# A change to a kernel

A Trainium2 kernel in raw Bass. Each change is traced through the code before it is run; then its result is given, and at the end why.

## The inputs

From the reference program:

~~~python
D_MODEL = 1024
BATCH = 1
SEQ = 128
DEPTH = 2
DEC_BATCH = 1
DEC_SEQ = 128
PAST_LEN = 128
GRID_W = 64
N_HEADS = 4
QK_NOPE = 128
QK_ROPE = 64
V_DIM = 128
Q_LORA = 384
KV_LORA = 256
POOL_W = 512
POOL_GROUPS = 4
POOL_WINDOWS = (2, 4, 8, 16)
POOL_CH = POOL_W // POOL_GROUPS
D_MIX = N_HEADS * V_DIM + POOL_W
D_IN = Q_LORA + KV_LORA + QK_ROPE + POOL_W
D_FF = 2816
N_EXPERTS = 8
TOP_K = 2
D_FF_EXPERT = 3584
N_DENSE = (DEPTH + 1) // 2
N_MOE = DEPTH // 2
ROPE_BASE = 10000.0
EPS = 1e-6
Q_BLOCK = 128
kernel_name = "hymba_mla_pool_prefix_dit_step"
_drawn_inputs = setup_inputs
def setup_inputs(seed: int = 0) -> dict:
    key = jax.random.key(seed)
    ks = iter(jax.random.split(key, 32))
    f32 = jnp.float32
    def nrm(shape, fan_in, mult=1.0):
        return jax.random.normal(next(ks), shape, f32) * (mult * fan_in ** -0.5)
    def gain(shape):
        return 1.0 + 0.02 * jax.random.normal(next(ks), shape, f32)
    return {
        "x_prompt": jax.random.normal(next(ks), (BATCH, SEQ, D_MODEL), f32),
        "x_sample": jax.random.normal(next(ks), (DEC_BATCH, DEC_SEQ, D_MODEL), f32),
        "c": jax.random.normal(next(ks), (DEC_BATCH, D_MODEL), f32),
        "cache_ckv": jax.random.normal(next(ks), (DEC_BATCH, DEPTH, PAST_LEN, KV_LORA), f32),
        "cache_kpe": jax.random.normal(next(ks), (DEC_BATCH, DEPTH, PAST_LEN, QK_ROPE), f32),
        "c_ctx": jax.random.normal(next(ks), (D_MODEL,), f32),
        "norm1_g": gain((DEPTH, D_MODEL)),
        "norm2_g": gain((DEPTH, D_MODEL)),
        "w_ada": nrm((DEPTH, D_MODEL, 6 * D_MODEL), D_MODEL, 0.5),
        "b_ada": 0.02 * jax.random.normal(next(ks), (DEPTH, 6 * D_MODEL), f32),
        "w_in": nrm((DEPTH, D_MODEL, D_IN), D_MODEL),
        "q_norm_g": gain((DEPTH, Q_LORA)),
        "kv_norm_g": gain((DEPTH, KV_LORA)),
        "w_uq": nrm((DEPTH, Q_LORA, N_HEADS * (QK_NOPE + QK_ROPE)), Q_LORA),
        "w_ukv": nrm((DEPTH, KV_LORA, N_HEADS * (QK_NOPE + V_DIM)), KV_LORA),
        "w_pool": nrm((DEPTH, POOL_GROUPS, POOL_CH, POOL_CH), POOL_CH),
        "pool_scale": gain((DEPTH, POOL_W)),
        "w_out": nrm((DEPTH, D_MIX, D_MODEL), D_MIX),
        "ffn_w_gate": nrm((N_DENSE, D_MODEL, D_FF), D_MODEL),
        "ffn_w_up": nrm((N_DENSE, D_MODEL, D_FF), D_MODEL),
        "ffn_w_down": nrm((N_DENSE, D_FF, D_MODEL), D_FF),
        "moe_w_router": nrm((N_MOE, D_MODEL, N_EXPERTS), D_MODEL),
        "moe_w_gate": nrm((N_MOE, N_EXPERTS, D_MODEL, D_FF_EXPERT), D_MODEL),
        "moe_w_up": nrm((N_MOE, N_EXPERTS, D_MODEL, D_FF_EXPERT), D_MODEL),
        "moe_w_down": nrm((N_MOE, N_EXPERTS, D_FF_EXPERT, D_MODEL), D_FF_EXPERT),
        "final_norm_g": gain((D_MODEL,)),
    }
def setup_inputs(seed=0):
    import zlib
    import numpy as np
    out = dict(_drawn_inputs(seed))
    spreads = {}
    factors = {'cache_kpe': 3.466,
     'norm1_g': 2.874,
     'norm2_g': 3.145,
     'q_norm_g': 7.433,
     'kv_norm_g': 2.89,
     'pool_scale': 5.742,
     'final_norm_g': 2.796}
    for name, (base, spread) in spreads.items():
        noise = np.random.default_rng([zlib.crc32(name.encode()), seed]).standard_normal(out[name].shape)
        drawn = base * np.exp(spread * noise) if base else spread * noise
        out[name] = __import__('jax').numpy.asarray(drawn.astype(out[name].dtype))
    for name, factor in factors.items():
        out[name] = (out[name] * factor).astype(out[name].dtype)
    return out
~~~

## The kernel

This version passes the check below. Parts that the changes do not touch are left out, as marked.

~~~python
import numpy as np
import concourse.bass as bass
from concourse import mybir
from contextlib import ExitStack
D = 1024
T = 128
DEPTH = 2
PAST = 128
GRID_W = 64
NH = 4
NOPE = 128
ROPE = 64
# ... lines 13 to 19 left out
NE = 8
FE = 3584
EPS = 1e-6
ROPE_BASE = 10000.0
KD = D // 128
# ... lines 25 to 27 left out
ADA = 6 * D
ADA_COLS = 512
ADA_ITEMS = ADA // ADA_COLS
# ... lines 31 to 36 left out
CAP = 96
ROUNDS = -(-N2 // CAP)
E_WIDTH = (512, 512, 512, 256)
E_COL = (0, 1024, 2048, 3072)
NSTEP = len(E_WIDTH)
# ... lines 42 to 51 stand in the diff
C_COLS = C_CNT + NG * 128
V_BADA, V_N1, V_N2 = 0, 96, 112
V_FIN, V_PS, V_QG, V_KG, V_CC, V_C = (128 + i for i in (0, 8, 16, 22, 26, 34))
V_B_ROWS = 42
def constants():
# ... lines 57 to 66 left out
    half = ROPE // 2
# ... lines 68 to 99 left out
def before_in_bank(m, what):
    def bank(x):
# ... lines 102 to 129 left out
MP0 = PIECE0[N0]
# ... lines 131 to 158 left out
EXPERT = expert_items()
E_ITEM = {x: i for i, x in enumerate(EXPERT)}
E_ITEMS = len(EXPERT)
GATE_UP = [i for i, x in enumerate(EXPERT) if x[0] == "gu"]
GATE_UP_END = [max(i for i in GATE_UP if EXPERT[i][1] == s) + 1 for s in range(NSTEP)]
# ... lines 164 to 166 left out
E_SLOT = [p % ESLOTS for p in E_PLACE]
# ... lines 168 to 175 left out
def program(nc, ins, consts, y_prompt, y_sample, new_ckv, new_kpe):
# ... lines 177 to 183 left out
    SCALE = float(NOPE + ROPE) ** -0.5
    ctx = ExitStack()
    with ctx:
        place_at = [-(-nc.sbuf_base // 32) * 32]
        def sb(name, *shape, dt=f32):
            t = nc.alloc_sbuf_tensor_at(name, list(shape), dt, offset=place_at[0])
            place_at[0] += -(-4 * int(np.prod(shape[1:])) // 32) * 32
            return t
        def sem(name):
            return ctx.enter_context(nc.semaphore(name))
# ... lines 194 to 200 left out
        xT = sb("xT", 128, KD, N2)
        sq = sb("sq", 128, KD, N2)
# ... lines 203 to 205 left out
        mod = sb("mod", 128, DEPTH, 48, 2)
        amod = sb("amod", 128, DEPTH, 2, KD, 2)
        mrow = sb("mrow", 128, 2, ADA_COLS)
        rt = sb("rt", 128, 2)
        msum = sb("msum", 128, 2, 4, 2)
        rtqk = sb("rtqk", 128, 4)
        wr = sb("wr", 128, KD, NE)
        kv_out = sb("kv_out", 128, KL + ROPE)
        stat = sb("stat", 128, 64)
# ... lines 215 to 220 stand in the diff
        hT = sq
        def words(*shape):
            return int(np.prod(shape))
        def view(t, at, *shape):
            a = t[:, at:at + words(*shape)]
# ... lines 226 to 234 left out
        at = [0]
# ... lines 236 to 257 left out
        poolT = sq[:, 0:NG, :]
        fsg, fh = view(hid, 0, 2, FC * 2), view(hid, 2 * FC * 2, 2, FC * 2)
        place_at[0] = arena_at
# ... lines 261 to 280 stand in the diff
        small_in, x_in, router_in = sem("small_in"), sem("x_in"), sem("router_in")
        ones_set, pads_set = sem("ones_set"), sem("pads_set")
        vecT_done, vecT_ready = sem("vecT_done"), sem("vecT_ready")
        xT_done, x_ready = sem("xT_done"), sem("x_ready")
        silu_zero, silu_ready, ada_used = sem("silu_zero"), sem("silu_ready"), sem("ada_used")
        mrow_ready, modT_done, mod_ready, amod_ready = (sem(x) for x in ("mrow_ready", "modT_done", "mod_ready", "amod_ready"))
        sq_ready, ss_done, ms_ready, rt_ready, rs_ready, rs_done = (sem(x) for x in ("sq_ready", "ss_done", "ms_ready", "rt_ready", "rs_ready", "rs_done"))
        rqk_ready, rqk_done = sem("rqk_ready"), sem("rqk_done")
        normed, h_ready, h_last_ready = sem("normed"), sem("h_ready"), sem("h_last_ready")
        hxh_ready, hx_ready = sem("hxh_ready"), sem("hx_ready")
        cacheT_ready, kv_done = sem("cacheT_ready"), sem("kv_done")
        u_ready, sqqk_ready, ssqk_done, kpe_rot_done = (sem(x) for x in ("u_ready", "sqqk_ready", "ssqk_done", "kpe_rot_done"))
        msqk_ready, rtqk_ready, qkvn_ready, kpe_ready = (sem(x) for x in ("msqk_ready", "rtqk_ready", "qkvn_ready", "kpe_ready"))
        qraw_ready, qpe_rot_done, qpe_ready = (sem(x) for x in ("qraw_ready", "qpe_rot_done", "qpe_ready"))
        k_ready, v_ready, s_done, nmx_ready, p_ready, pn_ready = (sem(x) for x in ("k_ready", "v_ready", "s_done", "nmx_ready", "p_ready", "pn_ready"))
        pT_done, pT_low_ready, pT_high_ready, o_done, oh_ready, ol_ready = (sem(x) for x in ("pT_done", "pT_low_ready", "pT_high_ready", "o_done", "oh_ready", "ol_ready"))
        pool_ready, pooledh_ready, pooledl_ready = (sem(x) for x in ("pool_ready", "pooledh_ready", "pooledl_ready"))
        kv_outT_done, kv_out_ready, stored = (sem(x) for x in ("kv_outT_done", "kv_out_ready", "stored"))
# ... lines 299 to 310 stand in the diff
            def __init__(self, eng, semaphore):
                self.eng, self.sem, self.n = eng, semaphore, 0
            def __call__(self, instruction):
                self.n += 1
                instruction.then_inc(self.sem, 1)
                self.eng.wait_ge(self.sem, self.n)
# ... lines 317 to 350 left out
        TURNED_BANKS = (3, 4, 5, 6)
        block = ctx.enter_context(nc.Block())
        @block.sync
        def _(sp):
# ... lines 355 to 368 left out
            for n, (kind, l, j) in enumerate(STREAM):
# ... lines 370 to 383 left out
                elif kind == "ada":
                    b, half = divmod(j, 2)
# ... lines 386 to 392 left out
            def load(e, i):
# ... lines 394 to 396 left out
                to = ering[:, E_SLOT[i], :]
# ... lines 398 to 414 left out
            def first_of_next(e, k):
                for i in range(E_FIRST):
                    sp.wait_ge(pieces_used, k * E_ITEMS + (MP0 + E_ITEMS + before_in_slot(i)))
# ... lines 418 to 423 left out
            for i in range(E_FIRST):
# ... lines 425 to 429 left out
                else:
                    sp.wait_ge(pieces_used, MP0)
                load(0, i)
            experts(0)
            sp.wait_ge(over_ready, 1)
            more = sp.value_load(over[0:1, 0:1])
            with sp.If(more > 0):
# ... lines 437 to 448 stand in the diff
            step = Steps(pool, pool_step)
            nc.gpsimd.memset(silu_c[:, :, :], 0.0).then_inc(silu_zero, 1)
            nc.gpsimd.memset(ones[:, :], 1.0).then_inc(ones_set, 1)
# ... lines 452 to 455 left out
            for l in range(DEPTH):
                pool.wait_ge(u_ready, l + 1)
                src = up
                for g, w in enumerate(POOL_WINDOWS):
# ... lines 460 to 468 left out
                    for b in range(2):
                        last = nc.gpsimd.tensor_tensor(poolT[:, g, b * T:(b + 1) * T], poolT[:, g, b * T:(b + 1) * T], up[:, g, b, PAD:PAD + T], ALU.subtract)
                    if g == NG - 1:
                        last.then_inc(pool_ready, 1)
                    else:
# ... lines 474 to 483 stand in the diff
            A = nc.scalar.activation
            act.dma_start(xin[:, 0, :], ins["x_prompt"].rearrange("b t d -> (b t) d")).then_inc(x_in, 16)
            act.dma_start(xin[:, 1, :], ins["x_sample"].rearrange("b t d -> (b t) d")).then_inc(x_in, 16)
            act.dma_start(wr[:, :, :], ins["moe_w_router"].rearrange("l (k p) n -> p (l k) n", p=128)).then_inc(router_in, 16)
            split = [0]
            def upto(q_end):
                for q in range(split[0], min(q_end, MP0)):
                    n = next(n for n in range(N0) if PIECE0[n + 1] > q)
                    half = q - PIECE0[n]
                    if half == 0:
                        act.wait_ge(in_slot[n % SLOTS], ARRIVED[n])
                    if q >= PIECES:
                        act.wait_ge(pieces_used, q - PIECES + 1)
                    raw = raw_piece(n, half)
                    A(next(halves(q, raw)), raw, ACT.Copy).then_inc(high_ready, 1)
# ... lines 499 to 509 left out
            def norm_a(t):
                squares(t, range(squared[0] - 4 * t, 4))
                act.wait_ge(ms_ready, t + 1)
                A(rt[:, :], rt[:, :], ACT.Sqrt).then_inc(rt_ready, 1)
# ... lines 514 to 536 left out
            def mixer(l):
# ... lines 538 to 571 left out
                for h in range(NH):
                    for b, (a, z) in enumerate(((0, T), (T, 3 * T))):
                        last = A(p[:, h, a:z], ps[:, 4 + h, a:z], ACT.Exp, bias=stat[:, 8 + 2 * h + b:9 + 2 * h + b],
                                 scale=SCALE, accum_out=stat[:, 16 + 2 * h + b:17 + 2 * h + b])
# ... lines 576 to 580 left out
                A(pT[:, 1, :], ps[:, 2, 0:3 * 128], ACT.Copy).then_inc(pT_low_ready, 1)
# ... lines 582 to 587 left out
                A(hx[:, 2:4, 0, :], ps[:, 5, :].rearrange("p (h t) -> p h t", h=2), ACT.Copy).then_inc(oh_ready, 1)
                act.wait_ge(kv_outT_done, l + 1)
                if l:
                    act.wait_ge(stored, 32)
                A(kv_out[:, :], ps[:, 3, 0:KL + ROPE], ACT.Copy).then_inc(kv_out_ready, 1)
                act.wait_ge(kv_out_ready, l + 1)
                act.dma_start(new_ckv[0, l], kv_out[:, 0:KL]).then_inc(stored, 16)
                act.dma_start(new_kpe[0, l], kv_out[:, KL:KL + ROPE]).then_inc(stored, 16)
# ... lines 596 to 600 left out
                gap = blocks_at("norm", l)
                take_rows(gap[0])
                upto(end("gate", 0, 0) if l == 0 else MP0)
# ... lines 604 to 609 stand in the diff
            mixer(0)
            for c in range(FSTEPS):
                upto(min(end("gate", 0, c) + AHEAD, within("gate", 0, c)))
                for m in blocks_at("norm", 0)[3:] if c == 0 else ():
                    take_rows(m)
                act.wait_ge(pieces_used, end("gate", 0, c))
# ... lines 616 to 620 left out
                upto(min(end("up", 0, c) + AHEAD, within("up", 0, c)))
                act.wait_ge(fh_ready, c + 1)
                if c >= 2:
# ... lines 624 to 634 stand in the diff
            A(h2[:, 1, 512:1024], ps[:, 3, :], ACT.Copy).then_inc(h2_ready, 1)
# ... lines 636 to 655 stand in the diff
                        A(sg[0:64, 1, 0:width], ps[0:64, 2, 0:width], ACT.Silu).then_inc(esg_ready, 1)
# ... lines 657 to 677 stand in the diff
            V = nc.vector
            split = [0]
            AHEAD = PIECES - 1
            def upto(q_end):
                for q in range(split[0], min(q_end, MP0)):
# ... lines 683 to 686 left out
                    V.tensor_tensor(lo, raw, hi, ALU.subtract).then_inc(low_ready, 1)
# ... lines 688 to 696 left out
            def norm_a(t, blocks=()):
                dve.wait_ge(ss_done, t + 1)
                V.tensor_scalar(rt[:, :], ps[:, 0, 0:2], 1.0 / D, EPS, ALU.mult, ALU.add).then_inc(ms_ready, 1)
                dve.wait_ge(rt_ready, t + 1)
                V.reciprocal(rt[:, :], rt[:, :]).then_inc(rs_ready, 1)
                for m in blocks:
                    take_mod(m)
                dve.wait_ge(rs_done, t + 1)
                rs = ps[:, 0, 256:512]
                if t == 2 * DEPTH:
                    for k in range(KD):
                        V.scalar_tensor_tensor(hT[:, k, :], xT[:, k, :], vecT[:, V_FIN + k:V_FIN + k + 1], rs, ALU.mult, ALU.mult).then_inc(h_ready, 1)
                else:
                    for q in (1, 0):
                        x = slice(4 * q, 4 * q + 4)
                        V.tensor_tensor(hT[:, x, :], xT[:, x, :], rs.rearrange("p (o t) -> p o t", o=1).to_broadcast([128, 4, N2]), ALU.mult).then_inc(normed, 1)
                    dve.wait_ge(normed, 2 * t + 2)
# ... lines 714 to 744 left out
            def residual(l, i, k, src):
                for b in range(2):
                    x = xT[:, k, b * T:(b + 1) * T]
                    last = V.scalar_tensor_tensor(x, src(k, b), mod[:, l, 24 * i + 16 + k, b:b + 1], x, ALU.mult, ALU.add)
                if k % 2:
                    last.then_inc(x_ready, 1)
                if k == KD - 1:
                    dve.wait_ge(x_ready, 4 * (2 * l + i + 2))
# ... lines 753 to 854 left out
            for c in range(FSTEPS):
# ... lines 856 to 860 left out
                dve.wait_ge(pieces_used, end("up", 0, c))
                dve.wait_ge(fsg_ready, c + 1)
                V.tensor_tensor(fh[:, c % 2, :], fsg[:, c % 2, :], ps[:, 1, :], ALU.mult).then_inc(fh_ready, 1)
                dve.wait_ge(fxh_ready, c + 1)
                dve.wait_ge(fh_ready, c + 1)
                V.tensor_tensor(fx[:, c % 2, :, 1, :], fh[:, c % 2, :].rearrange("p (k t) -> p k t", t=N2), fx[:, c % 2, :, 0, :], ALU.subtract).then_inc(fx_ready, 1)
                for m in blocks_at("norm", 0)[3:] if c == 0 else blocks_at("ffn", c):
# ... lines 868 to 870 left out
            upto(min(end("down", 0, FSTEPS - 1) + AHEAD, within("down", 0, FSTEPS - 1)))
            dve.wait_ge(pieces_used, end("down", 0, FSTEPS - 1))
# ... lines 873 to 878 stand in the diff
            for b in range(2):
                last = V.max(rt8[:, b, :], lg[:, b, :])
# ... lines 881 to 892 left out
            V.tensor_tensor(oh[:, 2, :, :], oh[:, 0, :, :], oh[:, 1, :, :], ALU.add).then_inc(sel_ready, 1)
            dve.wait_ge(e1_ready, 1)
            step(V.tensor_scalar(stat[:, 52:54], stat[:, 26:28], 1.0, None, ALU.add))
            step(V.reciprocal(stat[:, 52:54], stat[:, 52:54]))
            step(V.tensor_tensor(stat[:, 54:56], stat[:, 52:54], stat[:, 26:28], ALU.mult))
            for b in range(2):
# ... lines 899 to 905 stand in the diff
            step(V.tensor_scalar(oh[:, 0, :, :], oh[:, 0, :, :], -1.0, None, ALU.add))
            dve.wait_ge(moe_zero, 1)
            def place(rnd):
                if rnd:
                    V.tensor_scalar(oh[:, 0, :, :], oh[:, 0, :, :], -float(CAP), None, ALU.add).then_inc(shift_ready, 1)
                    dve.wait_ge(shift_ready, rnd)
                iota = cst[:, C_IOTA:C_IOTA + CAP]
                for e in range(NE):
# ... lines 914 to 928 stand in the diff
                V.tensor_copy(over[:, :], stat[:, 57:58]).then_inc(over_ready, 1)
# ... lines 930 to 984 stand in the diff
            def arrived(kind, l, j):
                n = ITEM[kind, l, j]
# ... lines 987 to 1001 left out
            def norm(t):
                if t == 0:
                    pe.wait_ge(vecT_ready, 1)
                for k in range(KD):
                    if k % 2 == 0:
# ... lines 1007 to 1013 stand in the diff
                    last = mm(ps[:, 0, 256 + b * T:256 + (b + 1) * T], rt[:, b:b + 1].to_broadcast([128, 128]), ident, start=True, stop=True)
                last.then_inc(rs_done, 1)
# ... lines 1016 to 1026 left out
            def turn_mod(m):
                pe.wait_ge(mrow_ready, m + 1)
                before = before_in_bank(m, 2)
                if before is not None:
                    pe.wait_ge(mod_ready, before + 1)
# ... lines 1032 to 1059 left out
            def half_bank(bank, half):
                return ps[:, bank, half * N2:(half + 1) * N2]
# ... lines 1062 to 1196 left out
            def ffn_down(c):
                pe.wait_ge(fx_ready, c + 1)
                for k in range(FC // 128):
# ... lines 1200 to 1208 left out
                    last.then_inc(pieces_used, 1)
            for c in range(FSTEPS):
# ... lines 1211 to 1219 left out
                for m in blocks_at("norm", 0)[3:] if c == 0 else blocks_at("ffn", c):
                    turn_mod(m)
                if c == 1:
                    pe.wait_ge(mod_ready, blocks_at("norm", 0)[-1] + 1)
                if c:
# ... lines 1225 to 1241 stand in the diff
            mm(ps[:, 5, NE:2 * NE], tri, oh[:, 2, 1, :], start=True, stop=False)
            mm(ps[:, 5, NE:2 * NE], ones[:, :], oh[:, 2, 0, :], start=False, stop=True)
            for b in range(2):
                last = mm(ps[:, 5, 2 * NE:3 * NE], ones[:, :], oh[:, 2, b, :], start=b == 0, stop=b == 1)
            last.then_inc(rank_done, 1)
            def gather(e):
                for m in range(KD):
                    for b in range(2):
# ... lines 1250 to 1264 stand in the diff
            def experts(rnd):
# ... lines 1266 to 1284 stand in the diff
                        return ering[:, E_SLOT[i], :]
                    def gate_up(s, j):
                        i = E_ITEM["gu", s, j]
# ... lines 1288 to 1297 left out
                        last.then_inc(pieces_used, 1)
                    def turn(s):
                        width = E_WIDTH[s]
                        pe.wait_ge(eh_ready, k * NSTEP + (s + 1))
# ... lines 1302 to 1306 left out
                    def down(s, i):
                        w = arrived_e(E_ITEM["d", s, i]).rearrange("p (r n) -> p r n", r=2)
                        c, n = divmod(i, E_WIDTH[s] // 256)
                        if i == 0:
                            pe.wait_ge(ehT_first_ready, k * NSTEP + (s + 1))
                            pe.wait_ge(ehT_last_ready, k * NSTEP + (s + 1))
                        for odd, half, g, bank, group in DOWN:
                            u = 3 * c + g
                            h = (hT_first[:, 2 * n + odd, 32 * u:32 * u + 32] if u < 4 else hT_last[:, 2 * n + odd, 32 * (u - 4):32 * (u - 4) + 32])
# ... lines 1316 to 1358 stand in the diff
        "moe_w_router", "moe_w_gate", "moe_w_up", "moe_w_down", "final_norm_g"]
_OUTS = [(1, T, D), (1, T, D), (1, DEPTH, T, KL), (1, DEPTH, T, ROPE)]
def kernel(**inputs):
# ... lines 1362 to 1376 left out
~~~

## The check

Each version is built for the chip and then run in the instruction-level simulator with its race detector on. The run must end, and the outputs must be finite and agree with the reference within bounds. A version can fail by a data race, a semaphore race, a deadlock, NaN or inf, wrong values, a read of memory that it has not written, or a refusal by the build. The simulator fills memory that was never written with NaN and refuses most reads of bytes that still belong to an earlier tile.

## Change 1, to the kernel above

~~~diff
--- before.py
+++ after.py
@@ -42,10 +42,13 @@
 assert sum(2 * w for w in E_WIDTH) == FE
 UNITS = (tuple((0, u, u) for u in range(4)), tuple((1, u, u) for u in range(4)), ((0, 4, 0), (0, 5, 1), (1, 4, 2), (1, 5, 3)))
 DOWN = ((0, 0, 0, 3, 0), (0, 0, 1, 3, 1), (0, 0, 2, 3, 2), (0, 1, 2, 3, 3),
-        (0, 1, 0, 4, 0), (0, 1, 1, 4, 1), (1, 0, 2, 4, 2), (1, 0, 1, 4, 3),
-        (1, 0, 0, 5, 0), (1, 1, 1, 5, 1), (1, 1, 2, 5, 2), (1, 1, 0, 5, 3))
+        (1, 0, 0, 4, 0), (1, 0, 1, 4, 1), (1, 0, 2, 4, 2), (1, 1, 2, 4, 3),
+        (0, 1, 0, 5, 0), (0, 1, 1, 5, 1), (1, 1, 0, 5, 2), (1, 1, 1, 5, 3))
 TURN_BANK, GATHER_BANK = 6, 0
-COMBINE_BANKS = (3, 4, 5, 0)
+COMBINE = ((0, 0, 3), (0, 1, 4), (1, 0, 5), (1, 1, 0))
+PLACES_BANKS = (3, 4, 5, 6)
+X_BANK = {(0, 0): 4, (1, 0): 6, (0, 1): 1, (1, 1): 2}
+GATE_BANK = {(0, 0): 3, (0, 1): 5, (1, 0): 7, (1, 1): 0}
 PAD = 8
 TP = T + 2 * PAD
 C_ID, C_ROT, C_COS, C_SIN, C_TRI, C_IOTA, C_CNT = (128 * i for i in range(7))
@@ -215,6 +218,7 @@
         rt8 = sb("rt8", 128, 2, 8)
         rti = sb("rti", 128, 2, 8, dt=u32)
         oh = sb("oh", 128, 4, 2, NE)
+        w_slot = sb("w_slot", 128, 2, NE + 1)
         over = sb("over", 128, 1, dt=i32)
         place_at[0] += (ring_at + 64 - place_at[0]) % 128
         shared = place_at[0]
@@ -261,20 +265,24 @@
         fx = sb("fx", 128, 2, FC // 128, 2, N2, dt=f32r)
         place_at[0] = shared
         h2 = sb("h2", 128, 2, D)
-        P = sb("P", 128, NE + 1, 2, CAP)
-        PgT = sb("PgT", 128, NE + 1, 2, 128)
+        P = sb("P", 128, NE, 2, CAP)
+        PT = sb("PT", 128, NE + 1, 2, 128, dt=f32r)
         Y = sb("Y", 128, D)
+        PT_now = sb("PT_now", 128, 2, 128, dt=f32r)
+        Yh = sb("Yh", 128, D, dt=f32r)
+        Yl = sb("Yl", 128, D, dt=f32r)
         xg = sb("xg", 128, KD, CAP)
         hT_first = sb("hT_first", 128, 4, 128)
         hT_last = sb("hT_last", 128, 4, 64)
-        sg_at = place_at[0]
         sg = sb("sg", 128, 2, 512)
         hm = sb("hm", 128, 2, 512)
-        place_at[0] = sg_at
-        Pg = sb("Pg", 128, NE, 2, CAP)
-        place_at[0] = sg_at + 4 * 2048
-        yout = h2[:, :, :].rearrange("p b d -> p (b d)")
-        acc = sq
+        xt = sb("xt", 128, 2, D)
+        fin = sb("fin", 128, D)
+        assert place_at[0] <= nc.sbuf_usable_end, (place_at[0], nc.sbuf_usable_end)
+        yout = h2
+        spare = sq[:, :, :].rearrange("p k t -> p (k t)").rearrange("p (r n) -> p r n", r=4)
+        gated, squared_x = spare[:, 0:2, :], spare[:, 2:4, :]
+        gate = xT[:, :, :].rearrange("p k t -> p (k t)").rearrange("p (b d) -> p b d", b=2)
         ps = ctx.enter_context(nc.psum_tensor("ps", [128, 8, 512], f32))
         in_slot = [sem(f"in_slot{i}") for i in range(ESLOTS)]
         high_ready, low_ready, pieces_used, direct_used = (sem(x) for x in ("high_ready", "low_ready", "pieces_used", "direct_used"))
@@ -299,12 +307,18 @@
         fsg_ready, fh_ready, fxh_ready, fx_ready = (sem(x) for x in ("fsg_ready", "fh_ready", "fxh_ready", "fx_ready"))
         h2T_done, h2_ready, logits_done, sel_ready, rank_done = (sem(x) for x in ("h2T_done", "h2_ready", "logits_done", "sel_ready", "rank_done"))
         e1_ready, top2_ready = sem("e1_ready"), sem("top2_ready")
-        P_ready, Pg_ready, PgT_done, PgT_first_ready, PgT_last_ready = (sem(x) for x in ("P_ready", "Pg_ready", "PgT_done", "PgT_first_ready", "PgT_last_ready"))
+        P_ready, PT_done, PT_first_ready, PT_last_ready = (sem(x) for x in ("P_ready", "PT_done", "PT_first_ready", "PT_last_ready"))
+        now_ready = sem("now_ready")
+        xt_done, xt_first_ready, xt_last_ready = sem("xt_done"), sem("xt_first_ready"), sem("xt_last_ready")
+        gate_done, gate_first_ready, gate_last_ready = sem("gate_done"), sem("gate_first_ready"), sem("gate_last_ready")
         moe_zero, over_ready, shift_ready = sem("moe_zero"), sem("over_ready"), sem("shift_ready")
         esg_ready, eh_ready, ehT_done, ehT_first_ready, ehT_last_ready = (sem(x) for x in ("esg_ready", "eh_ready", "ehT_done", "ehT_first_ready", "ehT_last_ready"))
-        Y_even_ready, Y_moved, Y_ready, cmb_done, acc_ready = sem("Y_even_ready"), sem("Y_moved"), sem("Y_ready"), sem("cmb_done"), sem("acc_ready")
+        Y_even_ready, Y_ready, Yh_ready, Yl_ready = sem("Y_even_ready"), sem("Y_ready"), sem("Yh_ready"), sem("Yl_ready")
+        cmb_done, gated_ready, xt_added = sem("cmb_done"), sem("gated_ready"), sem("xt_added")
+        Y_even_end, Y_end, Yh_end, Yl_end, now_end = (sem(x) for x in ("Y_even_end", "Y_end", "Yh_end", "Yl_end", "now_end"))
+        cmb_end, gated_end, xt_end = sem("cmb_end"), sem("gated_end"), sem("xt_end")
+        fin_in, yss_ready, yrt_ready, yrs_ready, y_ready = sem("fin_in"), sem("yss_ready"), sem("yrt_ready"), sem("yrs_ready"), sem("y_ready")
         gat_done, xg_first_ready, xg_last_ready = sem("gat_done"), sem("xg_first_ready"), sem("xg_last_ready")
-        outT_done, y_first_ready, y_second_ready = (sem(x) for x in ("outT_done", "y_first_ready", "y_second_ready"))
         dve_step, act_step, pool_step = sem("dve_step"), sem("act_step"), sem("pool_step")
         ident = cst[:, C_ID:C_ID + 128]
         class Steps:
@@ -437,12 +451,9 @@
                 for rnd in range(1, ROUNDS):
                     first_of_next(0, NE * rnd - 1)
                     experts(rnd)
-            sp.wait_ge(y_first_ready, 1)
-            sp.wait_ge(y_second_ready, 1)
-            sp.dma_start(y_prompt, yout[:, 0:D]).then_inc(stored, 16)
-            sp.wait_ge(y_first_ready, 2)
-            sp.wait_ge(y_second_ready, 2)
-            sp.dma_start(y_sample, yout[:, D:2 * D]).then_inc(stored, 16)
+            for b, to in enumerate((y_prompt, y_sample)):
+                sp.wait_ge(y_ready, b + 1)
+                sp.dma_start(to, yout[:, b, :]).then_inc(stored, 16)
             sp.wait_ge(stored, 16 * (2 + 2 * DEPTH))
         @block.gpsimd
         def _(pool):
@@ -474,10 +485,7 @@
                         step(last)
                     src = dst
             pool.wait_ge(h2T_done, 1)
-            nc.gpsimd.memset(P[:, NE, :, :], 0.0)
-            nc.gpsimd.memset(PgT[:, 0, :, :], 0.0)
-            nc.gpsimd.memset(hm[:, 1, :], 0.0)
-            nc.gpsimd.memset(acc[:, :, :], 0.0).then_inc(moe_zero, 1)
+            nc.gpsimd.memset(hm[:, 1, :], 0.0).then_inc(moe_zero, 1)
         @block.scalar
         def _(act):
             step = Steps(act, act_step)
@@ -604,6 +612,10 @@
                 norm_a(2 * l + 1)
                 for m in gap[1:2]:
                     take_rows(m)
+                if l:
+                    act.wait_ge(xt_done, 1)
+                    for b, half in ((0, 0), (1, 0), (0, 1)):
+                        A(xt[:, b, 512 * half:512 * (half + 1)], ps[:, X_BANK[b, half], :], ACT.Copy).then_inc(xt_first_ready, 1)
                 norm_b(2 * l + 1, l == 0)
                 for m in gap[2:3]:
                     take_rows(m)
@@ -624,11 +636,15 @@
                     act.wait_ge(pieces_used, end("down", 0, c - 2))
                 A(fx[:, c % 2, :, 0, :], fh[:, c % 2, :].rearrange("p (k t) -> p k t", t=N2), ACT.Copy).then_inc(fxh_ready, 1)
             mixer(1)
+            act.wait_ge(gate_done, 2)
+            for b, half in ((0, 0), (1, 1)):
+                A(gate[:, b, 512 * half:512 * (half + 1)], ps[:, GATE_BANK[b, half], :], ACT.Copy).then_inc(gate_first_ready, 1)
             act.wait_ge(top2_ready, 1)
             A(stat[:, 26:28], stat[:, 24:26], ACT.Exp).then_inc(e1_ready, 1)
             act.wait_ge(e1_ready, 1)
             A(stat[:, 28:29], stat[:, 24:25], ACT.Silu).then_inc(esg_ready, 1)
             act.wait_ge(h2T_done, 1)
+            act.dma_start(fin[:, :], ins["final_norm_g"].rearrange("(o n) -> o n", o=1).to_broadcast([128, D])).then_inc(fin_in, 16)
             A(h2[:, 0, 0:512], ps[:, 0, :], ACT.Copy)
             A(h2[:, 0, 512:1024], ps[:, 1, :], ACT.Copy)
             A(h2[:, 1, 0:512], ps[:, 2, :], ACT.Copy)
@@ -636,20 +652,28 @@
             def take_xg(n):
                 act.wait_ge(gat_done, n)
                 A(xg[:, 0:4, :], ps[:, GATHER_BANK, 0:4 * CAP].rearrange("p (k t) -> p k t", k=4), ACT.Copy).then_inc(xg_first_ready, 1)
-            def take_Y():
-                A(Y[0:CAP, 0:512], ps[0:CAP, 3, :], ACT.Copy)
-                A(Y[0:64, 512:1024], ps[0:64, 4, :], ACT.Copy).then_inc(Y_even_ready, 1)
+            def take_Y(n, even=Y_even_ready, added=Y_ready, high_half=Yh_ready):
+                A(Y[0:CAP, 0:512], ps[0:CAP, 3, :], ACT.Copy).then_inc(even, 1)
+                A(Y[64:CAP, 512:1024], ps[96:128, 3, :], ACT.Copy).then_inc(even, 1)
+                A(Y[0:64, 512:1024], ps[0:64, 5, :], ACT.Copy).then_inc(even, 1)
+                for half in range(2):
+                    act.wait_ge(added, 2 * n - 1 + half)
+                    A(Yh[0:CAP, 512 * half:512 * (half + 1)], Y[0:CAP, 512 * half:512 * (half + 1)], ACT.Copy).then_inc(high_half, 1)
             def experts(rnd):
-                take_xg(9 * rnd + 1)
-                act.wait_ge(PgT_done, rnd + 1)
-                for i in (0, 1):
-                    last = A(PgT[0:CAP, 2 * i + 1:2 * i + 3, :, :], ps[0:CAP, TURNED_BANKS[i], :].rearrange("p (e b t) -> p e b t", e=2, b=2), ACT.Copy)
-                last.then_inc(PgT_first_ready, 1)
-                act.wait_ge(PgT_last_ready, rnd + 1)
-                def expert(e):
+                if rnd:
+                    act.wait_ge(pieces_used, NE * rnd * E_ITEMS + MP0)
+                    take_Y(NE * rnd)
+                take_xg(NE * rnd + 1)
+                def expert(e, begins=False, ends=False):
                     k = e + NE * rnd
-                    act.wait_ge(pieces_used, k * E_ITEMS + MP0)
-                    take_Y()
+                    if begins:
+                        act.wait_ge(PT_done, rnd + 1)
+                        for i in (0, 1):
+                            last = A(PT[0:CAP, 2 * i + 1:2 * i + 3, :, :], ps[0:CAP, PLACES_BANKS[i], :].rearrange("p (e b t) -> p e b t", e=2, b=2), ACT.Copy)
+                        last.then_inc(PT_first_ready, 1)
+                    else:
+                        act.wait_ge(pieces_used, k * E_ITEMS + MP0)
+                        take_Y(k)
                     for s, width in enumerate(E_WIDTH):
                         act.wait_ge(pieces_used, k * E_ITEMS + (MP0 + GATE_UP_END[s]))
                         A(sg[:, 0, 0:width], ps[:, 0, 0:width], ACT.Silu)
@@ -657,21 +681,28 @@
                         act.wait_ge(ehT_done, k * NSTEP + (s + 1))
                         n = width // 128
                         A(hT_first[:, 0:n, :], ps[:, TURN_BANK, 0:width].rearrange("p (n t) -> p n t", n=n), ACT.Copy).then_inc(ehT_first_ready, 1)
-                    take_xg(k + (rnd + 2))
-                with act.Fori(0, NE) as e:
+                    if not ends:
+                        take_xg(k + 2)
+                expert(0, begins=True)
+                with act.Fori(1, NE - 1) as e:
                     expert(e)
-                act.wait_ge(pieces_used, NE * (rnd + 1) * E_ITEMS + MP0)
-                take_Y()
+                expert(NE - 1, ends=True)
             experts(0)
             act.wait_ge(over_ready, 1)
             more = act.value_load(over[0:1, 0:1])
             with act.If(more > 0):
                 for rnd in range(1, ROUNDS):
                     experts(rnd)
-            norm_a(2 * DEPTH)
-            act.wait_ge(outT_done, 1)
+                act.wait_ge(pieces_used, NE * ROUNDS * E_ITEMS + MP0)
+            act.wait_ge(pieces_used, NE * E_ITEMS + MP0)
+            take_Y(1, Y_even_end, Y_end, Yh_end)
             for b in range(2):
-                A(yout[:, b * D:b * D + 512], ps[:, 1 + 2 * b, :], ACT.Copy).then_inc(y_first_ready, 1)
+                for half in range(2):
+                    act.wait_ge(xt_end, 2 * b + half + 1)
+                    A(squared_x[:, half, :], xt[:, b, 512 * half:512 * (half + 1)], ACT.Square,
+                      accum_out=stat[:, 2 * b + half:2 * b + half + 1]).then_inc(yss_ready, 1)
+                act.wait_ge(yrt_ready, 2 * b + 1)
+                A(rt[:, b:b + 1], rt[:, b:b + 1], ACT.Sqrt, scale=1.0 / D).then_inc(yrt_ready, 1)
         @block.vector
         def _(dve):
             step = Steps(dve, dve_step)
@@ -873,6 +904,12 @@
             for k in range(KD):
                 residual(0, 1, k, lambda k, b: ps[:, 2 + k // 2, (k % 2) * N2 + b * T:(k % 2) * N2 + (b + 1) * T])
             mixer(1)
+            b, half = 1, 1
+            dve.wait_ge(xt_done, 1)
+            V.tensor_copy(xt[:, b, 512 * half:512 * (half + 1)], ps[:, X_BANK[b, half], :]).then_inc(xt_last_ready, 1)
+            dve.wait_ge(gate_done, 2)
+            for b, half in ((0, 1), (1, 0)):
+                V.tensor_copy(gate[:, b, 512 * half:512 * (half + 1)], ps[:, GATE_BANK[b, half], :]).then_inc(gate_last_ready, 1)
             dve.wait_ge(logits_done, 1)
             lg = stat[:, 32:48].rearrange("p (b e) -> p b e", b=2)
             step(V.tensor_copy(lg, ps[:, 4, 0:16].rearrange("p (b e) -> p b e", b=2)))
@@ -899,7 +936,7 @@
                 last = V.tensor_scalar(oh[:, 0, b, :], oh[:, 0, b, :], stat[:, 52 + b:53 + b], None, ALU.mult)
             step(last)
             for b in range(2):
-                last = V.scalar_tensor_tensor(oh[:, 3, b, :], oh[:, 1, b, :], stat[:, 54 + b:55 + b], oh[:, 0, b, :], ALU.mult, ALU.add)
+                last = V.scalar_tensor_tensor(w_slot[:, b, 1:], oh[:, 1, b, :], stat[:, 54 + b:55 + b], oh[:, 0, b, :], ALU.mult, ALU.add)
             step(last)
             dve.wait_ge(rank_done, 1)
             step(V.scalar_tensor_tensor(oh[:, 0, :, :], ps[:, 5, 0:16].rearrange("p (b e) -> p b e", b=2), 1.0, oh[:, 2, :, :], ALU.add, ALU.mult))
@@ -914,15 +951,13 @@
                     for b in range(2):
                         last = V.tensor_scalar(P[:, e, b, :], iota, oh[:, 0, b, e:e + 1], None, ALU.is_equal)
                     last.then_inc(P_ready, 1)
-                for e in range(NE):
-                    for b in range(2):
-                        last = V.tensor_scalar(Pg[:, e, b, :], iota, oh[:, 0, b, e:e + 1], oh[:, 3, b, e:e + 1], ALU.is_equal, ALU.mult)
-                    last.then_inc(Pg_ready, 1)
-            def take_PgT(rnd):
-                dve.wait_ge(PgT_done, rnd + 1)
+            def take_PT(rnd):
+                dve.wait_ge(PT_done, rnd + 1)
                 for i in (2, 3):
-                    last = V.tensor_copy(PgT[0:CAP, 2 * i + 1:2 * i + 3, :, :], ps[0:CAP, TURNED_BANKS[i], :].rearrange("p (e b t) -> p e b t", e=2, b=2))
-                last.then_inc(PgT_last_ready, 1)
+                    last = V.tensor_copy(PT[0:CAP, 2 * i + 1:2 * i + 3, :, :], ps[0:CAP, PLACES_BANKS[i], :].rearrange("p (e b t) -> p e b t", e=2, b=2))
+                last.then_inc(PT_last_ready, 1)
+                dve.wait_ge(PT_first_ready, rnd + 1)
+                dve.wait_ge(PT_last_ready, rnd + 1)
             def count_over():
                 step(V.reduce_max(stat[:, 56:57], ps[:, 5, 16:16 + NE], AX.X))
                 step(V.tensor_scalar(stat[:, 57:58], stat[:, 56:57], OVER_LIMIT, None, ALU.is_gt))
@@ -930,55 +965,76 @@
             def take_xg(n):
                 dve.wait_ge(gat_done, n)
                 V.tensor_copy(xg[:, 4:8, :], ps[:, GATHER_BANK + 1, 0:4 * CAP].rearrange("p (k t) -> p k t", k=4)).then_inc(xg_last_ready, 1)
-            def add_Y(n):
-                dve.wait_ge(Y_even_ready, n)
-                V.tensor_copy(Y[64:96, 512:1024], ps[96:128, 3, :]).then_inc(Y_moved, 1)
-                dve.wait_ge(Y_moved, n)
-                for odd, half, g, bank, j in DOWN:
-                    if odd:
-                        y = Y[32 * g:32 * g + 32, 512 * half:512 * (half + 1)]
-                        last = V.tensor_tensor(y, ps[32 * j:32 * j + 32, bank, :], y, ALU.add)
-                last.then_inc(Y_ready, 1)
-            def add_up(done):
-                for r, bank in enumerate(COMBINE_BANKS):
-                    dve.wait_ge(cmb_done, done + (r + 1))
-                    a = acc[:, 2 * r:2 * r + 2, :]
-                    V.tensor_tensor(a, a, ps[:, bank, :].rearrange("p (k t) -> p k t", k=2), ALU.add).then_inc(acc_ready, 1)
+            def add_Y(e, n, even=Y_even_ready, added=Y_ready, high_half=Yh_ready, low_half=Yl_ready, now=now_ready):
+                places = PT[0:CAP, e, :, :] if isinstance(e, int) else PT[0:CAP, bass.ds(e, 1), :, :].rearrange("p o b t -> p (o b) t")
+                V.tensor_copy(PT_now[0:CAP, :, :], places).then_inc(now, 1)
+                def odd(a, z, half, bank, at):
+                    y = Y[a:z, 512 * half:512 * (half + 1)]
+                    return V.tensor_tensor(y, ps[at:at + z - a, bank, :], y, ALU.add)
+                def low_of(half):
+                    x = slice(512 * half, 512 * (half + 1))
+                    dve.wait_ge(high_half, 2 * n - 1 + half)
+                    V.tensor_tensor(Yl[0:CAP, x], Y[0:CAP, x], Yh[0:CAP, x], ALU.subtract).then_inc(low_half, 1)
+                dve.wait_ge(even, 3 * n - 2)
+                odd(0, CAP, 0, 4, 0).then_inc(added, 1)
+                dve.wait_ge(even, 3 * n - 1)
+                odd(64, CAP, 1, 4, 96)
+                low_of(0)
+                dve.wait_ge(even, 3 * n)
+                odd(0, 64, 1, 5, 64).then_inc(added, 1)
+                low_of(1)
+            def add_up(e, n, combined=cmb_done, weighted=gated_ready, summed=xt_added):
+                for r, (b, half, bank) in enumerate(COMBINE):
+                    x = slice(512 * half, 512 * (half + 1))
+                    w = w_slot[:, b, e:e + 1] if isinstance(e, int) else w_slot[:, b, bass.ds(e, 1)]
+                    dve.wait_ge(combined, 4 * n - 3 + r)
+                    V.scalar_tensor_tensor(gated[:, r % 2, :], ps[:, bank, :], w, gate[:, b, x], ALU.mult, ALU.mult).then_inc(weighted, 1)
+                    dve.wait_ge(weighted, 4 * n - 3 + r)
+                    V.tensor_tensor(xt[:, b, x], xt[:, b, x], gated[:, r % 2, :], ALU.add).then_inc(summed, 1)
             def experts(rnd):
+                if rnd:
+                    add_Y(NE, NE * rnd)
+                    add_up(NE, NE * rnd)
                 place(rnd)
                 if rnd == 0:
                     count_over()
-                take_xg(9 * rnd + 1)
-                take_PgT(rnd)
-                def expert(e):
+                take_xg(NE * rnd + 1)
+                def expert(e, begins=False, ends=False):
                     k = e + NE * rnd
-                    add_Y(k + (rnd + 1))
+                    if begins:
+                        take_PT(rnd)
+                    else:
+                        add_Y(e, k)
                     for s, width in enumerate(E_WIDTH):
                         dve.wait_ge(esg_ready, k * NSTEP + (s + 2))
                         V.tensor_tensor(hm[:, 0, 0:width], sg[:, 0, 0:width], ps[:, 1, 0:width], ALU.mult)
                         V.tensor_tensor(hm[0:64, 1, 0:width], sg[0:64, 1, 0:width], ps[64:128, 2, 0:width], ALU.mult).then_inc(eh_ready, 1)
-                        if s == 0:
-                            add_up(k * 4 + 4 * rnd)
+                        if s == 0 and not begins:
+                            add_up(e, k)
                         dve.wait_ge(ehT_done, k * NSTEP + (s + 1))
                         n = width // 128
                         V.tensor_copy(hT_last[:, 0:n, :], ps[:, TURN_BANK + 1, 0:width].rearrange("p (n t) -> p n t", n=n)[:, :, 0:64]).then_inc(ehT_last_ready, 1)
-                    take_xg(k + (rnd + 2))
-                with dve.Fori(0, NE) as e:
+                    if not ends:
+                        take_xg(k + 2)
+                expert(0, begins=True)
+                with dve.Fori(1, NE - 1) as e:
                     expert(e)
-                add_Y(9 * (rnd + 1))
-                add_up(36 * rnd + 32)
-                dve.wait_ge(acc_ready, 36 * (rnd + 1))
+                expert(NE - 1, ends=True)
             experts(0)
             more = dve.value_load(over[0:1, 0:1])
             with dve.If(more > 0):
                 for rnd in range(1, ROUNDS):
                     experts(rnd)
-            for k in range(KD):
-                residual(1, 1, k, lambda k, b: acc[:, k, b * T:(b + 1) * T])
-            norm_a(2 * DEPTH)
-            dve.wait_ge(outT_done, 1)
+            add_Y(NE, 1, Y_even_end, Y_end, Yh_end, Yl_end, now_end)
+            add_up(NE, 1, cmb_end, gated_end, xt_end)
+            dve.wait_ge(fin_in, 16)
             for b in range(2):
-                V.tensor_copy(yout[:, b * D + 512:(b + 1) * D], ps[:, 2 + 2 * b, :]).then_inc(y_second_ready, 1)
+                dve.wait_ge(yss_ready, 2 * b + 2)
+                V.tensor_scalar(rt[:, b:b + 1], stat[:, 2 * b:2 * b + 1], stat[:, 2 * b + 1:2 * b + 2], EPS * D, ALU.add, ALU.add).then_inc(yrt_ready, 1)
+                dve.wait_ge(yrt_ready, 2 * b + 2)
+                V.reciprocal(rt[:, b:b + 1], rt[:, b:b + 1]).then_inc(yrs_ready, 1)
+                dve.wait_ge(yrs_ready, b + 1)
+                V.scalar_tensor_tensor(yout[:, b, :], xt[:, b, :], rt[:, b:b + 1], fin[:, :], ALU.mult, ALU.mult).then_inc(y_ready, 1)
         @block.tensor
         def _(pe):
             mm = nc.tensor.matmul
@@ -1007,7 +1063,13 @@
                         pe.wait_ge(sq_ready, 4 * t + k // 2 + 1)
                     for b in range(2):
                         last = mm(ps[:, 0, b:b + 1], sq[:, k, b * T:(b + 1) * T], ones[:, 0:1], start=k == 0 and b == 0, stop=k == KD - 1, skip_group_check=True)
-                last.then_inc(ss_done, 1)
+                    if k == KD - 1:
+                        last.then_inc(ss_done, 1)
+                    if t == 2 * DEPTH - 1:
+                        for b in range(2):
+                            last = nc.tensor.transpose(ps[:, X_BANK[b, k // 4], k % 4 * 128:(k % 4 + 1) * 128], xT[:, k, b * T:(b + 1) * T], ident)
+                        if k == KD - 1:
+                            last.then_inc(xt_done, 1)
             def spread(t):
                 pe.wait_ge(rs_ready, t + 1)
                 for b in range(2):
@@ -1225,17 +1287,31 @@
                     ffn_down(c - 1)
             ffn_down(FSTEPS - 1)
             mixer(1)
+            pe.wait_ge(mod_ready, DEPTH * ADA_ITEMS)
+            for i, ((b, half), bank) in enumerate(GATE_BANK.items()):
+                if bank == 0:
+                    pe.wait_ge(normed, 2 * (2 * DEPTH - 1) + 2)
+                for k in range(4 * half, 4 * half + 4):
+                    row = mod[:, 1, 40 + k, b:b + 1].to_broadcast([128, 128])
+                    last = mm(ps[:, bank, k % 4 * 128:(k % 4 + 1) * 128], row, ident, start=True, stop=True)
+                if i % 2:
+                    last.then_inc(gate_done, 1)
             pe.wait_ge(h_ready, 4)
             pe.wait_ge(h_last_ready, 4)
             pe.wait_ge(router_in, 16)
+            pe.wait_ge(xt_first_ready, 1)
             for b in range(2):
                 for k in range(KD):
                     last = mm(ps[:, 4, b * NE:(b + 1) * NE], hT[:, k, b * T:(b + 1) * T], wr[:, k, :], start=k == 0, stop=k == KD - 1)
             last.then_inc(logits_done, 1)
+            pe.wait_ge(xt_first_ready, 3)
+            pe.wait_ge(xt_last_ready, 1)
+            pe.wait_ge(gate_first_ready, 2)
             for b in range(2):
                 for k in range(KD):
                     last = nc.tensor.transpose(ps[:, 2 * b + k // 4, (k % 4) * 128:(k % 4 + 1) * 128], hT[:, k, b * T:(b + 1) * T], ident)
             last.then_inc(h2T_done, 1)
+            pe.wait_ge(gate_last_ready, 2)
             pe.wait_ge(sel_ready, 1)
             tri = cst[:, C_TRI:C_TRI + 128]
             mm(ps[:, 5, 0:NE], tri, oh[:, 2, 0, :], start=True, stop=True)
@@ -1250,15 +1326,17 @@
                         rhs = P[:, e, b, :] if isinstance(e, int) else P[:, bass.ds(e, 1), b, :].rearrange("p o t -> p (o t)")
                         last = mm(ps[:, GATHER_BANK + m // 4, (m % 4) * CAP:(m % 4 + 1) * CAP], h2[:, b, m * 128:(m + 1) * 128], rhs, start=b == 0, stop=b == 1)
                 last.then_inc(gat_done, 1)
-            def combine(e, hidden=None):
-                for r, bank in enumerate(COMBINE_BANKS):
-                    if hidden is not None and r == 3:
+            def combine(n, hidden=None, now=now_ready, added=Y_ready, halves_of_Y=(Yh_ready, Yl_ready), combined=cmb_done):
+                pe.wait_ge(now, n)
+                for r, (b, half, bank) in enumerate(COMBINE):
+                    if hidden is not None and bank == 0:
                         pe.wait_ge(eh_ready, hidden)
-                    for q in range(2):
-                        m = 2 * r + q
-                        rhs = PgT[0:CAP, e, :, :] if isinstance(e, int) else PgT[0:CAP, bass.ds(e, 1), :, :].rearrange("p o b t -> p (o b) t")
-                        last = mm(half_bank(bank, q), Y[0:CAP, m * 128:(m + 1) * 128], rhs, start=True, stop=True)
-                    last.then_inc(cmb_done, 1)
+                    for part, (y, ready) in enumerate(zip((Yh, Yl), halves_of_Y)):
+                        pe.wait_ge(ready, 2 * n - 1 + half)
+                        if half == 0:
+                            pe.wait_ge(added, 2 * n)
+                        last = mm(ps[:, bank, :], PT_now[0:CAP, b, :], y[0:CAP, 512 * half:512 * (half + 1)], start=part == 0, stop=part == 1)
+                    last.then_inc(combined, 1)
             def wait_xg(n):
                 pe.wait_ge(xg_first_ready, n)
                 pe.wait_ge(xg_last_ready, n)
@@ -1266,19 +1344,19 @@
                 pe.wait_ge(h2_ready, 1)
                 pe.wait_ge(moe_zero, 1)
                 if rnd:
-                    pe.wait_ge(acc_ready, 36 * rnd)
+                    combine(NE * rnd)
+                    pe.wait_ge(gated_ready, 4 * NE * rnd)
                 pe.wait_ge(P_ready, NE * rnd + 1)
                 gather(0)
-                pe.wait_ge(over_ready, 1)
-                for e in range(NE):
-                    pe.wait_ge(Pg_ready, NE * rnd + e + 1)
-                    for b in range(2):
-                        c = (2 * (e % 2) + b) * 128
-                        last = nc.tensor.transpose(ps[0:CAP, TURNED_BANKS[e // 2], c:c + 128], Pg[:, e, b, :], ident)
-                last.then_inc(PgT_done, 1)
-                pe.wait_ge(PgT_first_ready, rnd + 1)
-                pe.wait_ge(PgT_last_ready, rnd + 1)
-                def expert(e):
+                def turn_places():
+                    pe.wait_ge(over_ready, 1)
+                    for e in range(NE):
+                        pe.wait_ge(P_ready, NE * rnd + e + 1)
+                        for b in range(2):
+                            c = (2 * (e % 2) + b) * 128
+                            last = nc.tensor.transpose(ps[0:CAP, PLACES_BANKS[e // 2], c:c + 128], P[:, e, b, :], ident)
+                    last.then_inc(PT_done, 1)
+                def expert(e, begins=False, ends=False):
                     k = e + NE * rnd
                     def arrived_e(i):
                         pe.wait_ge(in_slot[E_SLOT[i]], k * E_PER_SLOT[E_SLOT[i]] + (MOE_ARRIVED[E_SLOT[i]] + E_ARRIVED[i]))
@@ -1316,43 +1394,42 @@
                             last = mm(ps[32 * group:32 * group + 32, bank, :], h, w[:, odd, 512 * half:512 * (half + 1)],
                                       start=(s, i) == (0, 0), stop=(s, i) == (NSTEP - 1, 2 * E_WIDTH[s] // 256 - 1))
                         last.then_inc(pieces_used, 1)
-                    wait_xg(k + (rnd + 1))
+                    wait_xg(k + 1)
                     for i, (what, s, j) in enumerate(EXPERT):
                         if what == "gu":
                             gate_up(s, j)
                         else:
                             down(s, j)
+                        if begins and i + 1 == GATE_UP_END[0] // 2:
+                            turn_places()
                         if i + 1 == GATE_UP_END[0]:
-                            pe.wait_ge(Y_ready, k + (rnd + 1))
-                            combine(e, k * NSTEP + 1)
+                            if begins:
+                                pe.wait_ge(PT_first_ready, rnd + 1)
+                                pe.wait_ge(PT_last_ready, rnd + 1)
+                            else:
+                                combine(k, k * NSTEP + 1)
                             turn(0)
-                            pe.wait_ge(acc_ready, k * 4 + (4 * rnd + 4))
+                            if not begins:
+                                pe.wait_ge(gated_ready, 4 * k)
                         elif what == "d" and s < NSTEP - 1 and j == 2 * E_WIDTH[s] // 256 - 1:
                             turn(s + 1)
-                            if s + 1 == NSTEP - 1:
+                            if s + 1 == NSTEP - 1 and not ends:
                                 gather(e + 1)
+                expert(0, begins=True)
                 if rnd == 0:
-                    for e in range(NE):
+                    for e in range(1, NE - 1):
                         expert(e)
                 else:
-                    with pe.Fori(0, NE) as e:
+                    with pe.Fori(1, NE - 1) as e:
                         expert(e)
-                pe.wait_ge(Y_ready, 9 * (rnd + 1))
-                wait_xg(9 * (rnd + 1))
-                combine(NE)
+                expert(NE - 1, ends=True)
             experts(0)
             pe.wait_ge(over_ready, 1)
             more = pe.value_load(over[0:1, 0:1])
             with pe.If(more > 0):
                 for rnd in range(1, ROUNDS):
                     experts(rnd)
-            norm(2 * DEPTH)
-            spread(2 * DEPTH)
-            for k in range(KD):
-                pe.wait_ge(h_ready, 2 * DEPTH + k + 1)
-                for b in range(2):
-                    last = nc.tensor.transpose(ps[:, 1 + 2 * b + k // 4, (k % 4) * 128:(k % 4 + 1) * 128], hT[:, k, b * T:(b + 1) * T], ident)
-            last.then_inc(outT_done, 1)
+            combine(1, None, now_end, Y_end, (Yh_end, Yl_end), cmb_end)
 OVER_LIMIT = float(CAP)
 _INS = ["x_prompt", "x_sample", "c", "cache_ckv", "cache_kpe", "c_ctx", "norm1_g", "norm2_g", "w_ada", "b_ada", "w_in",
         "q_norm_g", "kv_norm_g", "w_uq", "w_ukv", "w_pool", "pool_scale", "w_out", "ffn_w_gate", "ffn_w_up", "ffn_w_down",
~~~

### Trace

1. Inventory, in diff order.
   - Constants: `DOWN` is reordered. `COMBINE`, `PLACES_BANKS`, `X_BANK` (4, 6, 1, 2) and `GATE_BANK` (3, 5, 7, 0) are new.
   - SBUF: `w_slot`, `PT`, `PT_now`, `Yh`, `Yl`, `xt`, `fin` are new. `gate` lies over `xT`; `gated` and `squared_x` lie over `sq`; `acc`, `Pg`, `PgT` go.
   - Semaphores: `PT_*`, `now_*`, `xt_*`, `gate_*`, `Yh_*`, `Yl_*`, `*_end`, `y*`.
   - SP stores by `y_ready`; the pool keeps one memset.
   - ACT: copies for `xt`, `gate`, `fin`, the new `take_Y`, peeled first and last experts, the final squares.
   - DVE: `w_slot`, `take_PT`, `add_Y`, `add_up`, the final scaling.
   - PE: transposes in `norm(3)`, gate matmuls, `turn_places`, the token-major `combine`, a final combine.

2. Does `DOWN` match the evacuation? Bank 3 holds even half 0 for g 0-2 in groups 0-2, and even half 1 g 2 in group 3. Bank 4 holds the odd parts likewise. Bank 5 has even half 1 g 0,1 at 0:64 and odd at 64:128. ACT reads `ps[0:CAP, 3]`, `ps[96:128, 3]`, `ps[0:64, 5]`. DVE adds `odd(0, CAP, 0, 4, 0)`, `odd(64, CAP, 1, 4, 96)`, `odd(0, 64, 1, 5, 64)`. All twelve blocks are covered once. The four groups of a bank sit in different quadrants, whose written-bits the Trainium skill (PSUM) calls independent.

3. Can ACT and DVE meet in bank 5? DVE touches it after `even` reaches 3n, which follows ACT's read of it. In this evacuation bank 4 is DVE's alone and bank 3 ACT's alone.

4. Handshake at n=1: even 1, DVE adds half 0 (`added` 1), ACT rounds `Yh` half 0 (`high_half` 1), DVE forms `Yl` half 0. Then even 3, `added` 2, `Yh` 2, `Yl` 2. ACT issues all three even copies before its first wait on `added`, so no cycle. At n=7 the targets are even 19 to 21, added 13 and 14, cmb 25 to 28. At n=8, in round 1, even reaches 24 and cmb 32, continuing without a gap.

5. `combine`: the first matmul waits `now`, `Yh` 2n-1 and `added` 2n. The last implies that every ACT and DVE read of banks 3, 4 and 5 has finished. Bank 0 waits `eh_ready` k*4+1, following Silu's read and DVE's product. DVE performs `add_up` only after that increment, and waits `ehT_done` only afterwards, while PE turns after combining. No cycle appears. PE then waits `gated_ready` 4k before banks 0, 3, 4, 5 are rewritten.

6. Operands: `PT_now[0:96, b, :]` and `y[0:96, 512]` are both f32r, K=96, M=128, N=512: one bank. The output is token by feature. `PT` slot 2i+1 receives expert 2i, so `PT[e]` and `w_slot[..., e]` both name expert e-1. Calls use 1 to 8, and the unwritten slot 0 is never read. `w_slot[:, b, 1:]` gets all eight weights. The dynamic slices select one column or one slot, on dim 1 or later.

7. Reuse of `PT_now`, `Y`, `Yh`, `Yl`: DVE rewrites `PT_now` and `Yl` after `add_up` waited for all four combines. ACT rewrites `Y` and `Yh` after `pieces_used` from later matmuls; matmuls complete in program order per the Trainium skill (TensorE). `Y` was read by DVE before the `Yl` increments PE waited for. Ordered.

8. `xt` is read and rewritten across experts, and no DVE wait names `xt_added`. Is the previous add complete? Between them DVE issues `hT_last` copies whose increments PE waits for before the combines DVE later awaits. The strict FIFO DVE queue places the add before those copies. For `gated`, each add waits `weighted`.

9. First expert: `turn_places` writes banks 3 to 6 halfway through gate-up, which uses banks 0 to 2. Bank 3 was released by `h2_ready`, bank 5 by `over_ready`, bank 6 by `xt_first_ready` 3; in later rounds `gated_ready` releases 3 to 5. `turn(0)` waits both `PT` semaphores, so bank 6 has been read. Gather counts run 1 to 8 and 9 onward; `ends` skips the ninth, matching the shorter `P`.

10. `norm(3)`: four 128-column transposes fill each of banks 4 and 6, then 1 and 2, while sums stay open in bank 0. Could DVE still be reading a residual source in bank 4 or 6 at k=0, when only `sq_ready` 13 has been waited for? The mixer's output banks are in left-out lines, so this cannot be settled. By k=6 all residual pairs are covered, so the gate banks 3, 5, 7 are safe from that reader. Bank 0 waits `normed` 8, equal to 2*3+2.

11. `gate` over `xT`: both copiers wait `gate_done` 2, which lies behind PE's `xT` transposes and behind `normed` 8, DVE's last read of `xT`. Row 40+k equals 24*1+16+k. A broadcast row times identity gives that value along features on each token. `mod_ready` must reach 24; no later mod step is printed and the old last residual needed the same block.

12. Banks before `h2T`: bank 4 waits `xt_first_ready` 1; banks 0 to 3 wait `xt_first_ready` 3, `xt_last_ready` 1, `gate_first_ready` 2; bank 5 waits `gate_last_ready` 2. DVE's copies precede its `logits_done` wait, so nothing is circular.

13. Memory: the printed MoE region grows from 42752 to 63488 bytes. The base and limit are not printed, so no total forms. `xt` is written before `h2T_done`; arena offsets are left out, though mixer(1)'s output has by then been consumed for all k.

14. Ending: ACT, DVE and PE use separate `_end` counters with n=1, valid with or without extra rounds. `xt_end` r+1 equals 2b+half+1. `yrt_ready` goes DVE 1, ACT 2, DVE 3, ACT 4, every increment after the opposite wait, so no target is ambiguous. The sum plus EPS*D, scaled 1/D, then root and reciprocal is the right norm. `fin_in` is waited for. `yout` over `h2` follows `cmb_end`, past all gathers. SP's final 96 is 4+2 transfers of 16.

15. No fault follows from the printed lines. The riskiest new access is the first transpose into banks 4 and 6 in `norm(3)`, partly resting on unseen banks; its printed guard is `pe.wait_ge(sq_ready, 4 * t + k // 2 + 1)`. For the expert path, `pe.wait_ge(added, 2 * n)` closes the bank reuse. The forecast is a pass, with space and that bank choice as the remaining doubt.

Verdict before the run: it passes the check (chance of passing: 80 in 100).

### Result

The version passed the check.

## Why change 1 passed

A near version failed with a data race:

~~~text
RaceCondition: Single-core race (core 0)
WRITE(xt_89) without proper synchronization with prior op READ(xt_89) which is Activation instruction #435, but this WRITE is only synchronized with Activation instructions through #434.
Prior Instruction I-2856 : ACT Activation wait:S[xt_added]>=1 out=[dt.float32@sq_55_set+1024:[[2048, 128], [1, 512]], dt.float32@stat_67_set:[[64, 128], [1, 1]]] in=[dt.float32@xt_89_set:[[2048, 128], [1, 512]], 0, 1, 0] func=ActivationFunctionType.Square  update:S[yss_ready]++1
[cut]
~~~

From that version to this one (the hunks that bear on the fault; 8 others are left out):

~~~diff
--- before.py
+++ after.py
@@ -316,4 +316,6 @@
         Y_even_ready, Y_ready, Yh_ready, Yl_ready = sem("Y_even_ready"), sem("Y_ready"), sem("Yh_ready"), sem("Yl_ready")
         cmb_done, gated_ready, xt_added = sem("cmb_done"), sem("gated_ready"), sem("xt_added")
+        Y_even_end, Y_end, Yh_end, Yl_end, now_end = (sem(x) for x in ("Y_even_end", "Y_end", "Yh_end", "Yl_end", "now_end"))
+        cmb_end, gated_end, xt_end = sem("cmb_end"), sem("gated_end"), sem("xt_end")
         fin_in, yss_ready, yrt_ready, yrs_ready, y_ready = sem("fin_in"), sem("yss_ready"), sem("yrt_ready"), sem("yrs_ready"), sem("y_ready")
         gat_done, xg_first_ready, xg_last_ready = sem("gat_done"), sem("xg_first_ready"), sem("xg_last_ready")
@@ -690,7 +694,10 @@
                 for rnd in range(1, ROUNDS):
                     experts(rnd)
+                act.wait_ge(pieces_used, NE * ROUNDS * E_ITEMS + MP0)
+            act.wait_ge(pieces_used, NE * E_ITEMS + MP0)
+            take_Y(1, Y_even_end, Y_end, Yh_end)
             for b in range(2):
                 for half in range(2):
-                    act.wait_ge(xt_added, 2 * b + half + 1)
+                    act.wait_ge(xt_end, 2 * b + half + 1)
                     A(squared_x[:, half, :], xt[:, b, 512 * half:512 * (half + 1)], ACT.Square,
                       accum_out=stat[:, 2 * b + half:2 * b + half + 1]).then_inc(yss_ready, 1)
@@ -967,23 +974,26 @@
                 def low_of(half):
                     x = slice(512 * half, 512 * (half + 1))
-                    dve.wait_ge(Yh_ready, 2 * n - 1 + half)
-                    V.tensor_tensor(Yl[0:CAP, x], Y[0:CAP, x], Yh[0:CAP, x], ALU.subtract).then_inc(Yl_ready, 1)
-                dve.wait_ge(Y_even_ready, 3 * n - 2)
-                odd(0, CAP, 0, 4, 0).then_inc(Y_ready, 1)
-                dve.wait_ge(Y_even_ready, 3 * n - 1)
+                    dve.wait_ge(high_half, 2 * n - 1 + half)
+                    V.tensor_tensor(Yl[0:CAP, x], Y[0:CAP, x], Yh[0:CAP, x], ALU.subtract).then_inc(low_half, 1)
+                dve.wait_ge(even, 3 * n - 2)
+                odd(0, CAP, 0, 4, 0).then_inc(added, 1)
+                dve.wait_ge(even, 3 * n - 1)
                 odd(64, CAP, 1, 4, 96)
                 low_of(0)
-                dve.wait_ge(Y_even_ready, 3 * n)
-                odd(0, 64, 1, 5, 64).then_inc(Y_ready, 1)
+                dve.wait_ge(even, 3 * n)
+                odd(0, 64, 1, 5, 64).then_inc(added, 1)
                 low_of(1)
-            def add_up(e, n):
+            def add_up(e, n, combined=cmb_done, weighted=gated_ready, summed=xt_added):
                 for r, (b, half, bank) in enumerate(COMBINE):
                     x = slice(512 * half, 512 * (half + 1))
                     w = w_slot[:, b, e:e + 1] if isinstance(e, int) else w_slot[:, b, bass.ds(e, 1)]
-                    dve.wait_ge(cmb_done, 4 * n - 3 + r)
-                    V.scalar_tensor_tensor(gated[:, r % 2, :], ps[:, bank, :], w, gate[:, b, x], ALU.mult, ALU.mult).then_inc(gated_ready, 1)
-                    dve.wait_ge(gated_ready, 4 * n - 3 + r)
-                    V.tensor_tensor(xt[:, b, x], xt[:, b, x], gated[:, r % 2, :], ALU.add).then_inc(xt_added, 1)
+                    dve.wait_ge(combined, 4 * n - 3 + r)
+                    V.scalar_tensor_tensor(gated[:, r % 2, :], ps[:, bank, :], w, gate[:, b, x], ALU.mult, ALU.mult).then_inc(weighted, 1)
+                    dve.wait_ge(weighted, 4 * n - 3 + r)
+                    V.tensor_tensor(xt[:, b, x], xt[:, b, x], gated[:, r % 2, :], ALU.add).then_inc(summed, 1)
             def experts(rnd):
+                if rnd:
+                    add_Y(NE, NE * rnd)
+                    add_up(NE, NE * rnd)
                 place(rnd)
                 if rnd == 0:
@@ -1011,6 +1021,4 @@
                     expert(e)
                 expert(NE - 1, ends=True)
-                add_Y(NE, NE * (rnd + 1))
-                add_up(NE, NE * (rnd + 1))
             experts(0)
             more = dve.value_load(over[0:1, 0:1])
@@ -1018,4 +1026,6 @@
                 for rnd in range(1, ROUNDS):
                     experts(rnd)
+            add_Y(NE, 1, Y_even_end, Y_end, Yh_end, Yl_end, now_end)
+            add_up(NE, 1, cmb_end, gated_end, xt_end)
             dve.wait_ge(fin_in, 16)
             for b in range(2):
~~~

The easiest place to break was the final read of `xt`. The near version waited on `xt_added` at `2 * b + half + 1`, targets 1 to 4. Each `add_up` raises that counter by 4, so the first combined expert already meets all four. Seven combines leave it at 28 before the last one of round 0. ACT could therefore square a half of `xt` before DVE's last add. The message shows this: the prior ACT read carries `wait:S[xt_added]>=1`, and the later write of `xt` is synchronised only through Activation #434, not the Square #435. The writer is not printed; it is likely DVE's add.

This version moves the last combine after the `If` and gives it fresh counters. `add_up(NE, 1, cmb_end, gated_end, xt_end)` is the only code that raises `xt_end`. So `act.wait_ge(xt_end, 2 * b + half + 1)` holds only once that half has its final add, in `COMBINE` order. Because `n` is 1, the targets are the same whether or not extra rounds ran. Between rounds the old counters continue at `NE * rnd`. The deciding rule comes from the code and the message: a cumulative wait orders a read only if earlier uses cannot meet its target.

The trace in hindsight. Step 14 decided it, with "separate `_end` counters with n=1" and `xt_end` r+1 equal to 2b+half+1. It did not say that `xt_added` would already have passed 4. The recounts hold: 19 to 21, 13 and 14, 25 to 28 in step 4, 42752 and 63488 bytes in step 13, 96 in step 14. Step 15 ranked the transposes into banks 4 and 6 as the riskiest access. Steps 10 and 13 left open a residual reader in those banks and the space total, both on left-out lines. The pass settles the space total for the build and shows no race reported for the banks; the chip was not run.

To carry over. When a final read waits on a counter that a loop also raises, compare the target with the count the loop has already reached, with and without conditional rounds; a fresh semaphore for the tail makes a small constant target valid.
